# A change to a kernel

A Trainium2 kernel in raw Bass. Each change is traced through the code before it is run; then its result is given, and at the end why.

## The inputs

From the reference program:

~~~python
D_MODEL = 1024
BATCH = 1
SEQ = 256
DEPTH = 2
N_MEM = 256
D_FF = 2816
EPS = 1e-6
GLA_HEADS = 4
GLA_DK = D_MODEL // 2 // GLA_HEADS
GLA_DV = D_MODEL // GLA_HEADS
GLA_GATE_RANK = 16
GLA_GATE_TAU = 16.0
GLA_CHUNK = 64
MLA_HEADS = 8
MLA_Q_RANK = 384
MLA_KV_RANK = 256
MLA_NOPE = 128
MLA_ROPE = 64
MLA_DV = 128
ROPE_BASE = 10000.0
Q_BLOCK = 128
MEM_HEADS = 4
MEM_DH = 128
MEM_Q_WIDTH = MEM_HEADS * MEM_DH
MIX_WIDTH = D_MODEL + MEM_Q_WIDTH
GLA_WIDTHS = (GLA_HEADS * GLA_DK, GLA_HEADS * GLA_DK, GLA_HEADS * GLA_DV,
              GLA_GATE_RANK, GLA_HEADS * GLA_DV, MEM_Q_WIDTH)
GLA_IN = sum(GLA_WIDTHS)
GLA_SPLITS = tuple(int(c) for c in np.cumsum(GLA_WIDTHS)[:-1])
MLA_WIDTHS = (MLA_Q_RANK, MLA_KV_RANK, MLA_ROPE, MEM_Q_WIDTH)
MLA_IN = sum(MLA_WIDTHS)
MLA_SPLITS = tuple(int(c) for c in np.cumsum(MLA_WIDTHS)[:-1])
N_GLA = (DEPTH + 1) // 2
N_MLA = DEPTH // 2
HEAD_DIM = 64
N_TOK_HEADS = 12
N_KV_HEADS = 3
GQA_GROUP = N_TOK_HEADS // N_KV_HEADS
def setup_inputs(seed=0):
    out = dict(first_inputs(seed))
    for name, value in second_inputs(seed + 1).items():
        if name != "x":
            out[name + "_2"] = value
    return out
def setup_inputs(seed=0):
    import zlib
    import numpy as np
    out = dict(_drawn_inputs(seed))
    spreads = {}
    factors = {'ffn1_norm': 2.892,
     'ffn2_norm': 3.92,
     'mem_norm': 8.0,
     'memq_norm': 8.0,
     'memk_norm': 8.0,
     'gla_out_norm': 4.428,
     'mla_q_norm': 8.0,
     'mla_kv_norm': 7.179,
     'mla_qn_norm': 8.0,
     'mla_qr_norm': 8.0,
     'mla_kn_norm': 8.0,
     'mla_kr_norm': 8.0,
     'mem_norm_g_2': 6.487,
     'g_mix_post_2': 20.883,
     'attn_sink_2': 64.0,
     'qk_norm_g_2': 38.906,
     'g_ffn_pre_2': 10.334,
     'g_ffn_post_2': 22.27}
    for name, (base, spread) in spreads.items():
        noise = np.random.default_rng([zlib.crc32(name.encode()), seed]).standard_normal(out[name].shape)
        drawn = base * np.exp(spread * noise) if base else spread * noise
        out[name] = __import__('jax').numpy.asarray(drawn.astype(out[name].dtype))
    for name, factor in factors.items():
        out[name] = (out[name] * factor).astype(out[name].dtype)
    return out
~~~

## The kernel

This version passes the check below. Parts that the changes do not touch are left out, as marked.

~~~python
from contextlib import ExitStack
import numpy as np
import concourse.bass as bass
from concourse import mybir
ALU = mybir.AluOpType
ACT = mybir.ActivationFunctionType
F32 = mybir.dt.float32
F32R = mybir.dt.float32r
U32 = mybir.dt.uint32
AX_X = mybir.AxisListType.X
P = 128
S = 256
TT = S // P
D = 1024
KD = D // P
FF = 2816
CH = FF // P
UNIT = 1024
EPS = 1e-6
NB = 4
RAW, RING, LEAD = 3, 6, 4
DRAIN = 3
BESIDE = {1: (0, 4), 2: (4, 6), 3: (6, 8)}
AHEAD = 3
GH, GDK, GDV, GC, GTAU, GRANK = 4, 128, 256, 64, 16.0, 16
MH, NOPE, ROPE, MDV, QR, KVR = 8, 128, 64, 128, 384, 256
XH, XD = 4, 128
CW = QR + KVR + ROPE
QH, KH, HD = 12, 3, 64
QW, KW, MW = QH * HD, KH * HD, 4 * HD
INW = QW + 2 * KW + MW
QKW = QW + KW
AXIAL = np.concatenate([np.arange(0, 16), np.arange(32, 48), np.arange(16, 32), np.arange(48, 64)])
ORDER_GLA = list(range(12))
ORDER_MLA = [8, 9, 10, 11] + list(range(8))
# ... lines 36 to 41 stand in the diff
MASKED = -1e30
HALF = [slice(0, 512), slice(512, D)]
def rotation(pos, dims, theta):
    inv = (1.0 / theta ** (np.arange(0, dims, 2, dtype=np.float32) / np.float32(dims))).astype(np.float32)
    ang = pos.astype(np.float32)[:, None] * inv[None, :]
# ... lines 47 to 55 left out
    cc, sc = rotation(pos % 64, HD // 2, 10000.0)
# ... lines 57 to 84 left out
def statistics():
    s = []
    for i in range(2):
        s += [(f"ffn1{i}", "fold", 2, D), (f"mem{i}", "fold", 2, D), (f"mix{i}", "fold", 2, D)]
# ... lines 89 to 93 left out
                  ("qn", "dve", TT * MH, NOPE), ("qr", "dve", TT * MH, ROPE)]
        s += [(f"ffn2{i}", "fold", 2, D)]
    s += [("mem2", "fold", 2, D)]
    for b in range(2):
# ... lines 98 to 106 stand in the diff
        at[name] = (n + 1, index[who], who, col, cols, mean)
        col += cols
    return at, col
STAT, STAT_W = statistics()
SQUARED = {name: TT * (n + 1) for n, name in enumerate(("memq0", "memq1", "memk1", "kn", "qn", "qr", "bq"))}
# ... lines 112 to 132 left out
class Pack:
    def __init__(self, w):
        self.w, self.units, self.turn = w, [], {}
    def rows(self, m, per=1):
# ... lines 137 to 160 left out
    def ffn(self, name, *_, **__):
        n = int(name[-1])
        if name.startswith("ffn"):
            a = name[:4]
            gate, up, down = (self.w[f"{a}_w_{x}"][n] for x in ("gate", "up", "down"))
        else:
            gate, up = self.w["w_gate_up_2"][n][:, :FF], self.w["w_gate_up_2"][n][:, FF:]
            down = self.w["w_down_2"][n]
# ... lines 169 to 183 left out
        self.wo, self.order = self.w["w_out"][0], ORDER_GLA
# ... lines 185 to 196 left out
        self.wo, self.order = self.w["w_out"][1], ORDER_MLA
    def gqa(self, b):
        w = self.w["w_in_2"][b]
        if b == 1:
            heads = w[:, :QKW].reshape(D, QH + KH, HD)[:, :, AXIAL]
# ... lines 202 to 206 left out
        self.wo, self.order = self.w["w_o_2"][b], ORDER_GQA
# ... lines 208 to 213 left out
def build(nc, units, x_in, mem_in, mem2_in, const_in, gain_in, row_in, alpha_in, out):
    NU = units.shape[0]
    with ExitStack() as ctx:
        def sb(name, shape, dt=F32):
            return ctx.enter_context(nc.sbuf_tensor(name, shape, dt))
        def sem(name):
            return ctx.enter_context(nc.semaphore(name))
        ps = ctx.enter_context(nc.psum_tensor("ps", [P, 8, 512], F32))
        ps_y = ps[:, 0:4, :].rearrange("p (t j) c -> p t (j c)", t=TT)
        raw = sb("raw", [P, RAW, UNIT])
        whi = sb("whi", [P, RING, UNIT], F32R)
        wlo = sb("wlo", [P, RING, UNIT], F32R)
        x = sb("x", [P, KD, S])
        rows = sb("rows", [P, TT, D])
        junk = sb("junk", [P, QR])
        acts = sb("acts", [P, 16, 2, S], F32R)
        act_hi, act_lo = acts[:, :, 0, :], acts[:, :, 1, :]
        sil = sb("sil", [P, 2, S])
        hid = sb("hid", [P, 2, S])
        hid_hi = sb("hid_hi", [P, 2, S], F32R)
        hid_lo = sb("hid_lo", [P, 2, S], F32R)
# ... lines 235 to 253 left out
        sums = sb("sums", [P, STAT_W])
        means = sb("means", [P, STAT_W])
        rstd = sb("rstd", [P, STAT_W])
        minus_sink = sb("minus_sink", [P, QH])
        minus_half = sb("minus_half", [P, 32])
# ... lines 259 to 269 left out
        def stat(name, t=rstd):
            _, _, _, col, cols, _ = STAT[name]
            return t[:, col:col + cols]
        raw_landed = [sem(f"raw_landed{n}") for n in range(RAW)]
        x_landed = [sem(f"x_landed{n}") for n in range(BANKS)]
# ... lines 275 to 280 left out
        unit_used = sem("unit_used")
        pool_step = sem("pool_step")
        ss_act = sem("ss_act")
        ss_dve = sem("ss_dve")
        mean_ready = sem("mean_ready")
        rstd_ready = sem("rstd_ready")
# ... lines 287 to 296 left out
        mean_cols = sem("mean_cols")
        spread_done = sem("spread_done")
        inv_ready = sem("inv_ready")
        q_out = sem("q_out")
# ... lines 301 to 306 stand in the diff
        turned = sem("turned")
        turn_hi = sem("turn_hi")
        turn_taken = sem("turn_taken")
        evac_act = sem("evac_act")
        evac_dve = sem("evac_dve")
        x_ready = sem("x_ready")
# ... lines 313 to 316 left out
        sum_done = sem("sum_done")
# ... lines 318 to 350 left out
        G_Q, G_K, G_A, G_B, G_C, G_QI, G_KJ, G_QX, G_KD, G_V = (1024 * n for n in range(10))
# ... lines 352 to 370 left out
        b_tab = at_arena(B_TAB, 512).rearrange("p (q n t c) -> p q n t c", q=2, n=4, t=TT)
        square_q = probT[:].rearrange("p k t s -> p (k t s)").rearrange("p (t n) -> p t n", t=TT)
        b_p, b_qT, b_kT = arena3(B_P, TT, INW), arena3(B_QT, QH // 2, S), arena3(B_KT, KH, S)
        b_kd = at_arena(B_KD, TT * KH * 2 * HD).rearrange("p (t k e d) -> p t k e d", t=TT, k=KH, e=2)
# ... lines 375 to 382 stand in the diff
            return a.unsqueeze(1).to_broadcast([P, 2, S])
        def peeled_chunks(m):
            return 8 if m == 0 else 4
        def memory_gain(m):
# ... lines 387 to 391 left out
        def memory_jobs(i):
            return [dict(q=[qmT[:, h, t * P:(t + 1) * P] for t in range(TT)], k=kmT[:, h, :], more=None,
                         v=[vm[:, t, h * XD:(h + 1) * XD] for t in range(TT)],
                         rows=(0, XD), kt=(ORDER_GLA, ORDER_MLA)[i].index(8 + h), causal=False, mask=None, sink=None,
# ... lines 396 to 407 left out
        def gqa_jobs(b):
            jobs = []
            memory = []
            for h in range(4):
                r = slice(64 * (h % 2), 64 * (h % 2) + 64)
                memory.append(dict(q=[qmT[r, h // 2, t * P:(t + 1) * P] for t in range(TT)],
                                 k=kmT[r, 2 * b + h // 2, :], more=None,
                                 v=[vm[:, t, b * 256 + h * HD:b * 256 + (h + 1) * HD] for t in range(TT)],
                                 rows=(r.start, HD), kt=ORDER_GQA.index(QH // 2 + h // 2), causal=False, mask=None, sink=None,
                                 rms=None))
            for h in range(QH):
                r, g = slice(64 * (h % 2), 64 * (h % 2) + 64), h // (QH // KH)
                jobs.append(dict(q=[b_qT[r, h // 2, t * P:(t + 1) * P] for t in range(TT)], k=b_kT[r, g, :],
                                 more=None, v=[b_p[:, t, QKW + g * HD:QKW + (g + 1) * HD] for t in range(TT)],
                                 rows=(r.start, HD), kt=ORDER_GQA.index(h // 2), causal=False,
# ... lines 423 to 447 left out
        def turn_tiles(src, n, width=P):
            return [[src[:, t, k * width:(k + 1) * width] for t in range(TT)] for k in range(n)]
        @block.sync
        def _(sp):
            def load(u, slot):
                sp.dma_start(raw[:, slot, :], units[u]).then_inc(raw_landed[slot], 16)
# ... lines 454 to 464 left out
            with sp.Fori(1, loops + 1) as i:
                for k in range(RING):
                    sp.wait_ge(lo_ready, i * RING + (k - RAW + 1))
                    sp.dma_start(raw[:, k % RAW, :],
                                 units[bass.ds(i * RING + k, 1)].rearrange("o p c -> p (o c)")
                                 ).then_inc(raw_landed[k % RAW], 16)
            for u in range((loops + 1) * RING, NU):
                sp.wait_ge(lo_ready, u - RAW + 1)
                load(u, u % RAW)
            for b in range(BANKS):
                sp.wait_ge(x_ready, KD * (XS - 1) + 2 * (b + 1))
                sp.dma_start(out[:, 2 * b:2 * b + 2, :], x[:, 2 * b:2 * b + 2, :]).then_inc(out_landed, 16)
            sp.wait_ge(out_landed, 16 * BANKS)
        @block.gpsimd
        def _(pool):
            nc.gpsimd.memset(ones[:], 1.0).then_inc(half_ready, 1)
# ... lines 481 to 487 stand in the diff
                        if b > 0:
                            if b > 1:
                                pool.wait_ge(pool_step, self.steps)
                            nc.gpsimd.tensor_tensor(sq[:, 0], sq[:, 0], sq[:, b], ALU.add).then_inc(pool_step, 1)
                            self.steps += 1
                    pool.wait_ge(pool_step, self.steps)
                    nc.gpsimd.tensor_tensor(fold[:, slot, :], sq[:, 0, 0:S], sq[:, 0, S:2 * S], ALU.add
                                            ).then_inc(fold_ready, 1)
                    self.squares += BANKS
                steps = 0
                def root(self, name):
                    n, index, _, col, cols, _ = STAT[name]
                    pool.wait_ge(mean_cols, index)
                    nc.gpsimd.tensor_tensor(rstd[:, col:col + cols], means[:, col:col + cols],
                                            minus_half[:, 0:cols], ALU.pow).then_inc(rstd_ready, 1)
                def stats(self, *names):
                    for name in names:
                        n, index, who, col, cols, mean = STAT[name]
                        self.means += 1
                        pool.wait_ge(ss_act if who == "act" else ss_dve, index)
                        nc.gpsimd.tensor_scalar(means[:, col:col + cols], sums[:, col:col + cols], 1.0 / mean, EPS,
                                                ALU.mult, ALU.add).then_inc(mean_ready, 1)
                        pool.wait_ge(mean_ready, self.means)
                        nc.gpsimd.tensor_tensor(rstd[:, col:col + cols], means[:, col:col + cols],
                                                minus_half[:, 0:cols], ALU.pow).then_inc(rstd_ready, 1)
                        if name in QUERY_SCALE:
                            pool.wait_ge(rstd_ready, n)
                            if name == "qn":
                                nc.gpsimd.tensor_tensor(decay[:], stat(name, means), stat(name), ALU.mult
                                                        ).then_inc(ratio_ready, 1)
                                pool.wait_ge(ratio_ready, 1)
                            nc.gpsimd.tensor_scalar(stat(name, means), stat(name), QUERY_SCALE[name][1], None,
                                                    ALU.mult).then_inc(scale_ready, 1)
                        if name == "qr":
                            pool.wait_ge(rstd_ready, n)
                            nc.gpsimd.tensor_tensor(stat(name), stat(name), decay[:], ALU.mult
                                                    ).then_inc(ratio_ready, 1)
                def load_memory(self, src):
                    pool.dma_start(mem_x, src).then_inc(mem_landed, 16)
# ... lines 527 to 538 left out
                def ffn(self, name, _g, _k, end, m=None, low=None):
                    self.squares += BANKS
                    self.root(name)
                    self.spreads += 1
                    if m == 0:
                        for n in range(BANKS):
                            pool.wait_ge(lo_ready, 6 + 2 * n)
                            pool.dma_start(mem_x[:, 2 * n:2 * n + 2, :], mem_in[:, 2 * n:2 * n + 2, :]
                                           ).then_inc(mem_landed, 16)
                    if m is not None:
                        self.folded(1)
# ... lines 550 to 556 stand in the diff
                    pool.wait_ge(inv_ready, self.spreads)
                    q = at_arena(G_Q, 1024).rearrange("p (h s) -> p h s", h=GH)
                    nc.gpsimd.tensor_tensor(q, q, inv_rms.unsqueeze(1).to_broadcast([P, GH, S]), ALU.mult
                                            ).then_inc(q_scaled, 1)
                    self.stats("memq0")
# ... lines 562 to 579 left out
                def rotate_queries(self):
# ... lines 581 to 594 left out
                    tt(v[:, :, :, 1, :], c, d, ALU.add).then_inc(rotated, 1)
# ... lines 596 to 602 left out
        def _(act):
            class Stages:
                u = used = 0
                g = th = 0
                xs = gu = jobs = steps = junked = ea = hs = folds = normeds = sums_ = 0
# ... lines 608 to 611 left out
                def projected(self, n):
                    self.used += n
                    act.wait_ge(unit_used, self.used)
                def split(self, n):
                    for _ in range(n):
# ... lines 617 to 620 left out
                        if u >= RING:
                            act.wait_ge(unit_used, u - RING + 1)
                        nc.scalar.activation(whi[:, u % RING, :], raw[:, u % RAW, :], ACT.Copy).then_inc(hi_ready, 1)
                        self.u += 1
                def take_hi(self, gains, dst):
                    for pair in pairs(list(enumerate(gains))):
                        self.g += 1
                        act.wait_ge(turned, self.g)
                        for n, (k, col) in enumerate(pair):
                            src = ps[:, 6 + (self.g - 1) % 2, n * S:(n + 1) * S]
                            scale = 1.0 if col is None else gain[:, col:col + 1]
                            ins = nc.scalar.activation(act_hi[:, dst + k, :], src, ACT.Copy, scale=scale)
                        ins.then_inc(turn_hi, 1)
                def squares(self, name, src):
                    for t, s_ in enumerate(src):
                        n, col = STAT[name][1], STAT[name][3]
                        self.square(s_, sums[:, col + t:col + t + 1], t == len(src) - 1)
                def square(self, src, total_, last):
# ... lines 639 to 643 left out
                    if last:
                        act.wait_ge(junked, self.junked)
                        nc.scalar.nop().then_inc(ss_act, 1)
                def high(self, src, at, k):
                    nc.scalar.activation(act_hi[:, k, :], src, ACT.Copy, scale=gain[:, at:at + 1]).then_inc(norm_hi, 1)
                def x_tile(self, k):
                    if self.xs:
                        act.wait_ge(x_ready, KD * (self.xs - 1) + k + 1)
# ... lines 652 to 655 left out
                def bank_squares(self, src, here):
                    if self.folds:
                        act.wait_ge(fold_ready, self.folds)
                    self.folds += 1
                    for b in range(BANKS):
                        here(b)
                        nc.scalar.activation(sq[:, b], src(b), ACT.Square).then_inc(square_ready, 1)
# ... lines 663 to 672 left out
                def take(self, dsts):
                    for pair in pairs(dsts):
                        self.g += 1
                        act.wait_ge(turned, self.g)
                        for n, (d, col) in enumerate(pair):
                            src = ps[:, 6 + (self.g - 1) % 2, n * S:(n + 1) * S].rearrange("p (t s) -> p t s", t=TT)
                            scale = 1.0 if col is None else gain[:, col:col + 1]
                            ins = nc.scalar.activation(d, src, ACT.Copy, scale=scale)
                        ins.then_inc(turn_taken, 1)
                def evacuate(self, units_, dst, banks, name):
                    self.projected(units_)
                    act.wait_ge(rstd_ready, STAT[name][0])
                    nc.scalar.activation(dst[:, 0, :], filled(banks[0], dst.shape[-1]), ACT.Copy,
                                         scale=stat(name)[:, 0:1]).then_inc(evac_act, 1)
# ... lines 687 to 710 left out
                def ffn(self, name, g, k, end, m=None, low=None):
# ... lines 712 to 720 left out
                    def raise_hi(u, i):
                        act.wait_ge(raw_landed[u % RAW], i * (16 * RING // RAW) + 16 * (u // RAW + 1))
                        act.wait_ge(unit_used, i * RING + (u - RING + 1))
                        nc.scalar.activation(whi[:, u % RING, :], raw[:, u % RAW, :], ACT.Copy).then_inc(hi_ready, 1)
                    def chunk(c, i, splits):
                        n, bank = self.gu + c + 1, 4 + 2 * (c % 2)
                        act.wait_ge(unit_used, i * RING + (U0 + (2 * (c + 1) if c < 3 else 3 * c)))
# ... lines 728 to 735 left out
                        if c >= 2:
                            act.wait_ge(unit_used, i * RING + (U0 + 3 * c + 1))
                        nc.scalar.activation(hid_hi[:, c % 2, :], hid[:, c % 2, :], ACT.Copy).then_inc(hid_hi_ready, 1)
# ... lines 739 to 749 left out
                    with act.Fori(0, (CH - peeled - 2) // 2) as i:
                        for c in (peeled, peeled + 1):
                            chunk(c, i, (0, 1, 2))
                    chunk(CH - 2, 0, left(CH - 2, (0, 1, 2)))
                    chunk(CH - 1, 0, left(CH - 1, (0, 1)))
                    self.u = U0 + 3 * CH + LEAD
                    self.used += 3 * CH
                    self.gu += CH
                    self.end(end)
                def end(self, end):
                    self.xs += 1
# ... lines 761 to 778 stand in the diff
                    self.end(end)
                def gla(self):
                    act.wait_ge(params_landed, 48)
                    self.split(7)
                    act.wait_ge(gla_dve, 2)
# ... lines 784 to 789 left out
                    nc.scalar.activation(at_arena(G_Q, 1024), ps[:, 0:2, :].rearrange("p a b -> p (a b)"), ACT.Copy,
                                         scale=GDK ** -0.5).then_inc(q_out, 1)
                    self.split(2)
                    act.wait_ge(gla_dve, 3)
                    last = at_arena(G_B, 1024).rearrange("p (m c) -> p m c", c=GC)[:, :, GC - 1]
                    nc.scalar.activation(decay[:], last, ACT.Exp, scale=1 / GTAU)
                    for dst, src, sc in ((G_QI, G_A, 1), (G_KJ, G_A, -1), (G_QX, G_B, 1), (G_KD, G_C, 1)):
                        nc.scalar.activation(at_arena(dst, 1024), at_arena(src, 1024), ACT.Exp,
                                             scale=sc / GTAU).then_inc(gla_act, 1)
# ... lines 799 to 822 left out
                def mla(self):
# ... lines 824 to 840 left out
                    act.wait_ge(ss_dve, STAT["memq1"][1])
# ... lines 842 to 847 left out
                    act.wait_ge(ss_dve, STAT["kn"][1])
# ... lines 849 to 853 left out
                    act.wait_ge(ss_dve, STAT["memk1"][1])
# ... lines 855 to 884 left out
                def pair_attention(self, jobs):
                    n, base = len(jobs) // 2, self.pairs
                    for s in range(n + 4):
# ... lines 888 to 895 left out
                        if 1 <= s <= n:
# ... lines 897 to 900 left out
                            for e in range(2):
# ... lines 902 to 904 left out
                                for t in range(TT):
                                    scale = HD ** -0.5 if job["rms"] is None else query_scale(job)[:, t:t + 1]
                                    ins = nc.scalar.activation(prob[:, j, t, :], ps[:, j, t * S:(t + 1) * S], ACT.Exp,
                                                               scale=scale, bias=top[:, j, t:t + 1],
                                                               accum_out=total[:, j, t:t + 1])
# ... lines 910 to 914 left out
                def attention(self, jobs, beside={}):
                    n, base = len(jobs), self.jobs
                    for s in range(n + 5):
                        if 1 <= s <= n:
                            j, job = s - 1, jobs[s - 1]
                            act.wait_ge(top_ready, base + j + 1)
                            for t in range(TT):
# ... lines 922 to 924 left out
                                src = scores_of(job, j, t)
                                scale = HD ** -0.5 if job["rms"] is None else query_scale(job)[:, t:t + 1]
# ... lines 927 to 956 left out
        def _(dve):
            V = nc.vector
            class Stages:
# ... lines 960 to 1011 left out
                def mean(self, name, bank):
                    _, _, _, col, cols, mean = STAT[name]
# ... lines 1014 to 1036 left out
                def evacuate(self, units_, dst, banks, name):
                    self.projected(units_)
                    dve.wait_ge(rstd_ready, STAT[name][0])
# ... lines 1040 to 1055 left out
                def square_sums(self, name, src, heads, width, tmp):
                    n, _, _, col, cols, _ = STAT[name]
# ... lines 1058 to 1062 left out
                def scale_heads(self, name, src, dst, heads, width):
                    n, _, _, col, cols, _ = STAT[name]
                    dve.wait_ge(rstd_ready, n)
# ... lines 1066 to 1098 left out
                def ffn(self, name, g, k, end, m=None, low=None):
# ... lines 1100 to 1104 left out
                    def lower(u, i):
                        dve.wait_ge(hi_ready, i * RING + (u + 1))
                        V.tensor_tensor(wlo[:, u % RING, :], raw[:, u % RAW, :], whi[:, u % RING, :].bitcast(F32),
                                        ALU.subtract).then_inc(lo_ready, 1)
                    def chunk(c, i, splits):
                        n, bank, both = self.gu + c + 1, 4 + 2 * (c % 2), gate_up_rms[:, c % 2]
                        dve.wait_ge(lows_out, i * 2 + n)
                        V.tensor_tensor(both, ps[:, bank:bank + 2, 0:S], both, ALU.add).then_inc(added_up, 1)
# ... lines 1113 to 1144 left out
                    chunk(CH - 1, 0, left(CH - 1, (0, 1)))
                    self.u = U0 + 3 * CH + LEAD
                    self.gu += CH
                    self.used += 3 * CH
                    self.end(end, low)
                def summed(self, b):
                    dve.wait_ge(*((sum_done, (BANKS - 1) * self.xs - BANKS + 2 + b) if b < BANKS - 1
                                  else (unit_used, self.used)))
                def end(self, end, low=None):
                    self.xs += 1
                    if self.xs == 1:
                        for b in range(BANKS):
# ... lines 1157 to 1170 stand in the diff
                            if low is not None and k >= 2:
                                self.low(x[:, k - 2, :], low + k - 2, k - 2)
                        if low is not None:
                            for k in range(KD - 2, KD):
                                self.low(x[:, k, :], low + k, k)
                    else:
                        for b in range(BANKS):
                            self.summed(b)
                            V.scalar_tensor_tensor(out=bank_of(x, b), in0=ps[:, b, :],
                                                   scalar=0.5 if end == "half" else 1.0, in1=bank_of(x, b),
                                                   op0=ALU.mult, op1=ALU.add).then_inc(x_ready, 2)
                def out(self, n, end):
# ... lines 1183 to 1185 left out
                def gla(self):
# ... lines 1187 to 1213 left out
                    end = bc[:, :, GC - 1:GC].to_broadcast([P, 4 * GH, GC])
# ... lines 1215 to 1270 left out
                    n, _, _, col, _, _ = STAT["gla"]
                    dve.wait_ge(rstd_ready, n)
# ... lines 1273 to 1285 left out
                def rotate(self, v, tables, tmp, before_write=None):
                    heads, half = v.shape[2], v.shape[4]
# ... lines 1288 to 1515 left out
        def _(pe):
            T = nc.tensor
            class Stages:
                u = g = ea = xs = gu = jobs = row_sets = diags = spreads = folds = his = outs = 0
                turned_away = False
                owner = {}
                def unit(self):
                    u = self.u
                    pe.wait_ge(lo_ready, u + 1)
                    self.u += 1
                    return u % RING
# ... lines 1527 to 1549 left out
                def columns_of_fold(self, slot, bank):
                    self.folds += 1
                    pe.wait_ge(fold_ready, self.folds)
# ... lines 1553 to 1558 left out
                def spread(self, bank):
# ... lines 1560 to 1562 left out
                    T.matmul(ps[:, bank, 0:S], ones[:], diag, start=True, stop=True).then_inc(spread_done, 1)
# ... lines 1564 to 1580 left out
                def bank_free(self, b):
                    if b < BANKS and self.xs and not self.turned_away:
                        pe.wait_ge(x_ready, KD * (self.xs - 1) + 2 * (b + 1))
                    if b in self.owner:
                        pe.wait_ge(*self.owner[b])
                def row_tile(self, kts, k, width, banks, per):
# ... lines 1587 to 1591 left out
                    hi, lo = (a[:, kt, :] for a in (act_hi, act_lo))
# ... lines 1593 to 1610 left out
                    if k % per == per - 1 or k == n - 1:
                        ins.then_inc(unit_used, 1)
                def norm_beside_keys(self, name, g, k, m):
# ... lines 1614 to 1622 left out
                    pe.wait_ge(mean_cols, STAT[name][1])
# ... lines 1624 to 1630 left out
                def sum_unit(self, slot, hi, lo, first, last):
                    for b in range(BANKS):
                        for d in range(2):
                            w = slice((2 * b + d) * P, (2 * b + d + 1) * P)
                            o = ps[:, b, d * S:(d + 1) * S]
                            T.matmul(o, wlo[:, slot, w], hi, start=first and d == 0, stop=False)
                            T.matmul(o, whi[:, slot, w], hi, start=False, stop=False)
                            ins = T.matmul(o, whi[:, slot, w], lo, start=False, stop=last and d == 1)
                        if last and b < BANKS - 1:
                            ins.then_inc(sum_done, 1)
                    ins.then_inc(unit_used, 1)
                def sum_rows(self, slot, hi, lo, first, last):
                    for t in range(TT):
                        q = slice(t * P, (t + 1) * P)
                        for n, w in enumerate(HALF):
                            o = ps_y[:, t, w]
                            T.matmul(o, hi[:, q], wlo[:, slot, w], start=first, stop=False)
                            T.matmul(o, hi[:, q], whi[:, slot, w], start=False, stop=False)
                            ins = T.matmul(o, lo[:, q], whi[:, slot, w], start=False, stop=last)
# ... lines 1650 to 1655 stand in the diff
                    sum_unit = self.sum_rows if end.startswith("fpost") else self.sum_unit
                    def columns(slot, bank):
                        for k in range(KD):
                            w = slice(k * P, (k + 1) * P)
                            T.matmul(ps[:, bank, :], whi[:, slot, w], acts[:, k].rearrange("p e s -> p (e s)"),
                                     start=k == 0, stop=False)
                        for k in range(KD):
                            w = slice(k * P, (k + 1) * P)
                            ins = T.matmul(ps[:, bank, 0:S], wlo[:, slot, w], act_hi[:, k, :], start=False,
                                           stop=k == KD - 1)
                        ins.then_inc(unit_used, 1)
                    def first_chunk():
# ... lines 1668 to 1679 left out
                        for turn_ in ((0,), (1,)) if alone else ((0, 1),):
                            if alone and turn_ == (1,):
                                pe.wait_ge(lo_ready, U0 + 2)
                            for hi in (True, False):
                                for k in range(KD):
                                    if turn_[0] == 0:
                                        pe.wait_ge(norm_hi if hi else norm_lo, his + k + 1)
                                    for n in turn_:
                                        ins = part(n, k, hi)
                                        if not hi and k == KD - 1:
                                            ins.then_inc(unit_used, 1)
                        self.his += KD
                    def gate(c, u, i):
                        pe.wait_ge(lo_ready, i * RING + (u + 1))
                        if c >= 2:
                            pe.wait_ge(added_up, i * 2 + (gu + c - 1))
                        columns(u % RING, 4 + 2 * (c % 2))
# ... lines 1697 to 1707 stand in the diff
                    up(1, U0 + 3, 0)
                    self.spread(0)
                    gate(2, U0 + 4, 0)
                    up(2, U0 + 5, 0)
                    pe.wait_ge(inv_ready, self.spreads)
                    down(0, 0, first=True)
                    gate(3, U0 + 7, 0)
                    up(3, U0 + 8, 0)
                    down(1, 0)
                    with pe.Fori(0, (CH - 4) // 2) as i:
                        for c in (4, 5):
# ... lines 1719 to 1726 stand in the diff
                def end(self, end):
                    self.xs += 1
# ... lines 1729 to 1752 stand in the diff
                    self.all_taken()
                    def features(out_):
                        slot = self.unit()
                        for k in range(KD):
                            w = slice(k * P, (k + 1) * P)
                            T.matmul(out_, whi[:, slot, w], act_hi[:, k, :], start=k == 0, stop=False)
                            T.matmul(out_, whi[:, slot, w], act_lo[:, k, :], start=False, stop=False)
                            ins = T.matmul(out_, wlo[:, slot, w], act_hi[:, k, :], start=False, stop=k == KD - 1)
                        ins.then_inc(unit_used, 1)
                    pe.wait_ge(inv_ready, self.spreads)
                    features(ps[:, 7, 0:S])
                    for b in range(BANKS):
# ... lines 1765 to 1836 left out
                def mla(self):
# ... lines 1838 to 1840 left out
                    pe.wait_ge(mean_cols, STAT["mix1"][1])
# ... lines 1842 to 1874 left out
                def gqa(self, b):
                    def heads():
# ... lines 1877 to 2013 left out
    rows = np.concatenate([w["mla_qr_norm"].ravel(), w["mla_kr_norm"].ravel(), w["qk_norm_g_2"][0][:, AXIAL].ravel(),
                           w["attn_sink_2"].ravel()])[None]
# ... lines 2016 to 2029 left out
~~~

## The check

Each version is built for the chip and then run in the instruction-level simulator with its race detector on. The run must end, and the outputs must be finite and agree with the reference within bounds. A version can fail by a data race, a semaphore race, a deadlock, NaN or inf, wrong values, a read of memory that it has not written, or a refusal by the build. The simulator fills memory that was never written with NaN and refuses most reads of bytes that still belong to an earlier tile.

## Change 1, to the kernel above

~~~diff
--- before.py
+++ after.py
@@ -36,6 +36,7 @@
 ORDER_GQA = [6, 7] + list(range(6))
 WIDE, CROSSED = ((0, 1), (2, 3)), ((4, 5), (0, 1))
 NARROW, LOWER, MIDDLE = ((4,), (5,)), ((0,), (1,)), ((2,), (3,))
+TURNED, TURNED_AWAY = (6, 7, 0, 1), (4, 5, 6, 7)
 BANKS = 4
 MEM_SLOT = 8
 MEMORY = range(MEM_SLOT, MEM_SLOT + KD)
@@ -98,9 +99,9 @@
         s += [(f"pre{b}", "fold", 2, D)]
         if b == 1:
             s += [("bk", "dve", TT * KH, HD), ("bq", "dve", TT * QH, HD)]
-        s += [(f"post{b}{t}", "act", 1, D) for t in range(TT)]
+        s += [(f"post{b}{t}", "act", 1 + t, 1) for t in range(TT)]
         s += [(f"fpre{b}", "fold", 2, D)]
-        s += [(f"fpost{b}{t}", "act", 1, D) for t in range(TT)]
+        s += [(f"fpost{b}{t}", "act", 1 + t, 1) for t in range(TT)]
     at, col, index = {}, 0, {"act": 0, "dve": 0, "fold": 0}
     for n, (name, who, cols, mean) in enumerate(s):
         index[who] += 1
@@ -301,6 +302,7 @@
         k_out = sem("k_out")
         q_scaled = sem("q_scaled")
         sum_squared = sem("sum_squared")
+        half_squared = sem("half_squared")
         sum_out = sem("sum_out")
         sum_out_act = sem("sum_out_act")
         sum_turned = sem("sum_turned")
@@ -375,8 +377,8 @@
         mem_x = arena3(A_MEM, KD, S)
         post_rows = arena3(0, TT, D)
         def turned_sum(k, end):
-            b = k % BANKS + (BANKS if end == "fpost0" else 0)
-            return ps[:, b, (k // BANKS) * S:(k // BANKS + 1) * S]
+            b = (TURNED_AWAY if end == "fpost0" else TURNED)[k // 2]
+            return ps[:, b, (k % 2) * S:(k % 2 + 1) * S]
         def bank_of(a, b):
             return a[:, 2 * b:2 * b + 2].rearrange("p k s -> p (k s)")
         def doubled(a):
@@ -481,7 +483,7 @@
             nc.gpsimd.memset(minus_half[:], -0.5).then_inc(half_ready, 1)
             pool.wait_ge(half_ready, 2)
             class Stages:
-                means = folds = squares = heads = 0
+                means = folds = squares = heads = halves = 0
                 def folded(self, slot):
                     for b in range(BANKS):
                         pool.wait_ge(square_ready, self.squares + b + 1)
@@ -550,7 +552,17 @@
                     self.end(end)
                 def end(self, end):
                     if end.startswith(("post", "fpost")):
-                        self.stats(*(f"{end}{t}" for t in range(TT)))
+                        self.stats(f"{end}0")
+                        _, index, _, col, _, _ = STAT[f"{end}1"]
+                        self.halves += 1
+                        pool.wait_ge(half_squared, self.halves)
+                        nc.gpsimd.tensor_scalar(means[:, col:col + 1], sums[:, col:col + 1], 1.0, EPS,
+                                                ALU.mult, ALU.add).then_inc(mean_ready, 1)
+                        self.means += 1
+                        pool.wait_ge(mean_ready, self.means)
+                        pool.wait_ge(ss_act, index)
+                        nc.gpsimd.tensor_scalar(rstd[:, col:col + 1], sums[:, col + 1:col + 2], means[:, col:col + 1],
+                                                -0.5, ALU.add, ALU.pow).then_inc(rstd_ready, 1)
                 def gla(self):
                     self.stats("memk0")
                     pool.wait_ge(q_out, 1)
@@ -761,18 +773,25 @@
                     if end.startswith(("post", "fpost")):
                         if self.folds:
                             act.wait_ge(fold_ready, self.folds)
+                        col = [STAT[f"{end}{t}"][3] for t in range(TT)]
+                        act.wait_ge(sum_done, (BANKS - 1) * self.xs - 1)
+                        self.mean_square(rows[:, 0, :], ps_y[:, 0, :], col[0])
+                        nc.scalar.nop().then_inc(ss_act, 1)
+                        act.wait_ge(sum_done, (BANKS - 1) * self.xs)
+                        self.mean_square(rows[:, 1, HALF[0]], ps_y[:, 1, HALF[0]], col[1])
+                        nc.scalar.nop().then_inc(half_squared, 1)
+                        act.wait_ge(unit_used, self.used)
+                        self.mean_square(rows[:, 1, HALF[1]], ps_y[:, 1, HALF[1]], col[1] + 1)
+                        nc.scalar.nop().then_inc(ss_act, 1)
                         for t in range(TT):
-                            col = STAT[f"{end}{t}"][3]
-                            act.wait_ge(*((sum_done, (BANKS - 1) * self.xs - BANKS + 3) if t == 0
-                                          else (unit_used, self.used)))
-                            nc.scalar.activation(rows[:, t, :], ps_y[:, t, :], ACT.Square,
-                                                 accum_out=sums[:, col:col + 1]).then_inc(sum_squared, 1)
-                            self.sums_ += 1
-                            act.wait_ge(sum_squared, self.sums_)
-                            nc.scalar.nop().then_inc(ss_act, 1)
-                        act.wait_ge(rstd_ready, STAT[f"{end}1"][0])
-                        nc.scalar.activation(post_rows[:, 1, HALF[1]], ps_y[:, 1, HALF[1]], ACT.Copy,
-                                             scale=stat(f"{end}1")).then_inc(sum_out_act, 1)
+                            act.wait_ge(rstd_ready, STAT[f"{end}{t}"][0])
+                            nc.scalar.activation(post_rows[:, t, HALF[1]], ps_y[:, t, HALF[1]], ACT.Copy,
+                                                 scale=stat(f"{end}{t}")[:, 0:1]).then_inc(sum_out_act, 1)
+                def mean_square(self, dst, src, col):
+                    nc.scalar.activation(dst, src, ACT.Square, scale=D ** -0.5, accum_out=sums[:, col:col + 1]
+                                         ).then_inc(sum_squared, 1)
+                    self.sums_ += 1
+                    act.wait_ge(sum_squared, self.sums_)
                 def out(self, n, end):
                     self.split(n - AHEAD)
                     self.used += n
@@ -1157,14 +1176,14 @@
                             dve.wait_ge(x_landed[b], 16)
                     if end.startswith(("post", "fpost")):
                         for t in range(TT):
-                            w = slice(0, D) if t == 0 else HALF[0]
                             dve.wait_ge(rstd_ready, STAT[f"{end}{t}"][0])
-                            V.tensor_scalar(post_rows[:, t, w], ps_y[:, t, w], stat(f"{end}{t}"), None, ALU.mult
-                                            ).then_inc(sum_out, 1)
+                            V.tensor_scalar(post_rows[:, t, HALF[0]], ps_y[:, t, HALF[0]], stat(f"{end}{t}")[:, 0:1], None,
+                                            ALU.mult).then_inc(sum_out, 1)
                         at = GAIN_AT["g_mix_post_2" if end.startswith("post") else "g_ffn_post_2"] + 8 * int(end[-1])
                         for k in range(KD):
-                            self.turns += 1
-                            dve.wait_ge(sum_turned, self.turns)
+                            if k % 2 == 0:
+                                self.turns += 1
+                                dve.wait_ge(sum_turned, self.turns)
                             V.scalar_tensor_tensor(out=x[:, k, :], in0=turned_sum(k, end), scalar=gain[:, at + k:at + k + 1],
                                                    in1=x[:, k, :],
                                                    op0=ALU.mult, op1=ALU.add).then_inc(x_ready, 1)
@@ -1650,6 +1669,19 @@
                             if last and (t, n) != (1, 1):
                                 ins.then_inc(sum_done, 1)
                     ins.then_inc(unit_used, 1)
+                def last_rows(self, units_):
+                    for t in range(TT):
+                        q = slice(t * P, (t + 1) * P)
+                        for n, w in enumerate(HALF):
+                            o = ps_y[:, t, w]
+                            for slot, hi, lo in units_:
+                                T.matmul(o, hi[:, q], wlo[:, slot, w], start=False, stop=False)
+                                T.matmul(o, hi[:, q], whi[:, slot, w], start=False, stop=False)
+                                ins = T.matmul(o, lo[:, q], whi[:, slot, w], start=False, stop=slot == units_[-1][0])
+                                if (t, n) == (1, 1):
+                                    ins.then_inc(unit_used, 1)
+                            if (t, n) != (1, 1):
+                                ins.then_inc(sum_done, 1)
                 def ffn(self, name, g, k_, end, m=None, low=None):
                     self.evacuated()
                     U0, gu = self.u, self.gu
@@ -1697,11 +1729,13 @@
                     def up(c, u, i):
                         pe.wait_ge(lo_ready, i * RING + (u + 1))
                         columns(u % RING, 5 + 2 * (c % 2))
-                    def down(c, i, first=False, last=False):
+                    def hidden(c, i):
                         u = U0 + (3 * c + 6 if c < CH - 2 else 2 * CH + c)
                         pe.wait_ge(hid_lo_ready, i * 2 + (gu + c + 1))
                         pe.wait_ge(lo_ready, i * RING + (u + 1))
-                        sum_unit(u % RING, hid_hi[:, c % 2, :], hid_lo[:, c % 2, :], first, last)
+                        return u % RING, hid_hi[:, c % 2, :], hid_lo[:, c % 2, :]
+                    def down(c, i, first=False, last=False):
+                        sum_unit(*hidden(c, i), first, last)
                     first_chunk()
                     gate(1, U0 + 2, 0)
                     self.columns_of_fold(0, 0)
@@ -1719,8 +1753,11 @@
                             gate(c, U0 + 3 * c - 2, i)
                             up(c, U0 + 3 * c - 1, i)
                             down(c - 2, i)
-                    down(CH - 2, 0)
-                    down(CH - 1, 0, last=True)
+                    if end.startswith("fpost"):
+                        self.last_rows([hidden(c, 0) for c in (CH - 2, CH - 1)])
+                    else:
+                        down(CH - 2, 0)
+                        down(CH - 1, 0, last=True)
                     self.u = U0 + 3 * CH
                     self.gu += CH
                     self.end(end)
@@ -1729,24 +1766,28 @@
                     if end.startswith(("post", "fpost")):
                         self.outs += 1
                         self.turned_away = end == "fpost0"
-                        pe.wait_ge(sum_out, TT * self.outs)
-                        for k in range(KD):
-                            if k == (BANKS if self.turned_away else BANKS - 1):
-                                pe.wait_ge(sum_out_act, self.outs)
-                            if k >= BANKS:
-                                pe.wait_ge(x_ready, KD * (self.xs - 1) + k - BANKS + 1)
-                            for t in range(TT):
+                        for t in range(TT):
+                            pe.wait_ge(sum_out, TT * (self.outs - 1) + t + 1)
+                            for k in range(KD):
+                                if k == KD // 2:
+                                    pe.wait_ge(sum_out_act, TT * (self.outs - 1) + t + 1)
                                 ins = T.transpose(turned_sum(k, end)[:, t * P:(t + 1) * P],
                                                   post_rows[:, t, k * P:(k + 1) * P], ident)
-                            ins.then_inc(sum_turned, 1)
+                                if t == TT - 1 and k % 2 == 1:
+                                    ins.then_inc(sum_turned, 1)
                 def out_tile(self, k):
+                    sum_unit = self.sum_rows if self.order is ORDER_GQA else self.sum_unit
+                    sum_unit(*self.head(k), k == 0, k == len(self.order) - 1)
+                def head(self, k):
                     if k in self.done:
                         pe.wait_ge(*self.done[k])
-                    sum_unit = self.sum_rows if self.order is ORDER_GQA else self.sum_unit
-                    sum_unit(self.unit(), act_hi[:, k, :], act_lo[:, k, :], k == 0, k == len(self.order) - 1)
+                    return self.unit(), act_hi[:, k, :], act_lo[:, k, :]
                 def out(self, n, end):
-                    for k in range(DRAIN, n):
+                    rows_last = end.startswith("post")
+                    for k in range(DRAIN, n - 2 if rows_last else n):
                         self.out_tile(k)
+                    if rows_last:
+                        self.last_rows([self.head(k) for k in (n - 2, n - 1)])
                     self.end(end)
                 def gla(self):
                     pe.wait_ge(params_landed, 48)
~~~

### Trace

1. The diff, in order.
- Constants: `TURNED = (6,7,0,1)` and `TURNED_AWAY = (4,5,6,7)`, banks for the transposed sums.
- `statistics`: `post{b}{t}` and `fpost{b}{t}` get `1 + t` columns and mean 1.
- New semaphore `half_squared`.
- `turned_sum`: bank by `k // 2`, half by `k % 2`.
- Pool `end`: `end0` through `stats`; `end1` from two partial sums.
- ACT `end`: three scaled squares, then copies of HALF[1] for both t.
- DVE `end`: HALF[0] for both t, with one `sum_turned` wait per pair of k.
- PE: `last_rows`, `hidden`, `head`, a t-outer transpose loop, and the `x_ready` waits removed.

2. Statistics columns. Each name still advances `index["act"]` by 1 and n by 1, so the `ss_act` and `rstd_ready` targets keep their numbering. `end1` owns col and col+1. ACT writes `sums` col (half 0) and col+1 (half 1). Pool writes `means[col]` and `rstd[col]`. Is the unwritten `rstd[col+1]` ever read? Both printed readers take `stat(...)[:, 0:1]`, so it is not. The three tables grow by 4 columns, 16 bytes per partition each. That is small growth, and the total cannot be formed from the printed lines.

3. Values. With `scale=D ** -0.5` = 1/32, each square is x²/1024, so the accumulator gives mean parts. `end0`: `sums * 1.0 + EPS`, then power -0.5. `end1`: `means[col] = s0 + EPS`, then `(s1 + means[col])` to -0.5. EPS enters once. The operand is a [P,1] fp32 pointer in SBUF plus an immediate. Pool touches no PSUM here.

4. Pool ordering. `self.means` rises once per `mean_ready` increment, so the wait before reading `means[col]` is exact. `sums[col]` is guarded by `half_squared`, which an ACT nop raises. Could that nop fire before the square lands? A nop is no completion signal by itself, but `mean_square` ends with `act.wait_ge(sum_squared, self.sums_)`, raised by the activation itself. The same wait covers both `ss_act` nops. `sums[col+1]` is read after `pool.wait_ge(ss_act, index)` for `end1`.

5. `last_rows` counts. For (t,n) = (0,0), (0,1), (1,0), `sum_done` rises once each; at (1,1) each unit raises `unit_used`. ACT at xs waits for 3xs-1 (banks 0 and 1 complete), 3xs (bank 2), then `unit_used` (bank 3). While ACT squares bank 2, PE can only be in bank 3. Every matmul has start=False, and the starts were issued at the first tile. Stop is tested by slot: consecutive units mod 6 differ, so only the last unit stops.

6. Does delaying the penultimate `unit_used` deadlock the feed? FFN, CH = 22: `hidden(21)` needs `hid_lo_ready`, hence ACT `chunk(21)`. That waits for `unit_used` U0+3·21 = U0+63 and U0+64. The latter is down(19), unit index 3·19+6 = 63, count 64, which is issued before `last_rows`. The pair is units 64 and 65. ACT finishes at u = U0+70, so its highest raise is U0+69, needing `unit_used` U0+69-6+1 = U0+64. It is already reached.

7. The same question in `out`, n = 8: tiles 3, 4, 5 go singly, then 6 and 7 together. Let E be the PE count after the stage. If the lead at the end is LEAD = 4, ACT's last split is E+3 and needs E-2, exactly the count before `last_rows`. This fits with nothing to spare. The entry computation of U0 in ffn is left out, but its closing line `self.u = U0 + 3 * CH + LEAD` shows the same lead convention.

8. Evacuation. DVE copies bank 0 into `post_rows[:,0,0:512]` after rstd of `end0`, and bank 2 after `end1`. ACT copies banks 1 and 3. The Trainium skill's PSUM page says two engines on one bank and quadrant collide even when both read. ACT squares banks 0 and 1 before `end0` is published; DVE reads bank 0 while ACT is on 2, 3 or 1. DVE reads bank 2 only after `ss_act` of `end1`, when all squares are done. No bank is shared in time.

9. Transposes. With outs = 1, t = 0: wait `sum_out` ≥ 1, k = 0..3 to banks 6, 6, 7, 7. At k = 4 wait `sum_out_act` ≥ 1, then k = 4..7 to banks 0, 0, 1, 1. Is bank 0 free? DVE's read is covered by `sum_out`. Bank 1 is covered by ACT's increment. Banks 2 and 3, perhaps still being read for t = 1, are untouched. t = 1 waits 2 and 2. On the last end (outs = 4) the values are 7, 7, 8, 8. Four `sum_turned` increments meet DVE's four waits. DVE reads bank 6 while PE writes bank 7, and so on. `sum_turned` now rises only after both tiles of a bank are written, so the removed `x_ready` waits, which kept PE from writing a bank's second tile while DVE read its first, protected a reuse that no longer occurs within the loop.

10. Are banks 6 and 7 idle when they are first written? FFN chunk 21 used 6 and 7; `hid_lo_ready` for it is waited on in `hidden`, and hid derives from both banks. In `out`, `head` waits `done[6]` and `done[7]` before the sums. Their entries are left out, but they must cover the high and low operands that are taken from PSUM.

11. The next stage after `post` or `fpost1`. `bank_free(0)` waits only for 2 tiles, yet bank 0 now holds k = 4, 5. Can PE overwrite it early? After `post` comes ffn: `first_chunk` uses chunk 0's banks 4 and 5, outside TURNED. It ends only after `norm_lo` at his+8, and DVE issues `self.low` for k = 7 behind all eight sums. Only then come `gate(1)` (bank 6) and `columns_of_fold(0, 0)` (bank 0). After `fpost1` only the output DMA follows, waiting on `x_ready`.

12. After `fpost0`, banks 0-3 are used without an `x_ready` wait. PE has by then waited `sum_out` and `sum_out_act` for both t, covering every ps_y reader. Banks 4-7 are released at x tiles 2, 4, 6, 8, against 5, 6, 7, 8 earlier. The removed PE wait reached only tile 4, so it was never the guard for these; the remaining guards had to reach at least the older numbers.

13. `post_rows[:,0,HALF[1]]` is now written by ACT instead of DVE. ACT has passed `unit_used` for every unit, so previous transposes and attention matmuls are finished.

14. Weighing: no printed line yields a fault. The riskiest accesses are the transposes into banks 6, 7, 0 and 1 without `bank_free`, closed by `hidden`/`head` before and by the full `norm_lo` wait in `first_chunk` after. Next is the zero-slack ring wait of step 7. Unseen owners and a possible clash of the name `head` leave some doubt. The forecast is a pass.

Verdict before the run: it passes the check (chance of passing: 82 in 100).

### Result

The version was refused by the build.

~~~text
AssertionError: tensor_scalar on nc.gpsimd: op0=add and op1=pow must each be one of bypass, add, subtract, mult, max, min, is_equal, is_gt, is_ge, is_le, is_lt, the Pool engine's TENSOR_SCALAR op set (neuron-cc: NCC_IXCG966 "Instruction engine check failed (Pool)"; a bit-vector op pair is a Vector-engine-only form there, NCC_IBIR766). not_equal and the bit-vector ops run on nc.vector.tensor_scalar; divide, pow, mod and abs_max on neither engine's tensor_scalar
  line 613, in _: model(Stages())
  line 132, in model: s.out(8, f"post{b}")
  line 609, in out: self.end(end)
  line 564, in end: nc.gpsimd.tensor_scalar(rstd[:, col:col + 1], sums[:, col + 1:col + 2], means[:, col:col + 1],
~~~

## Trying a fix

The build refuses the second `nc.gpsimd.tensor_scalar` that the change adds to Pool's `end`: `op0=add` is in Pool's op set, `op1=pow` is not. Line 564 is its first line; line 132 shows it reached from `s.out(8, f"post{b}")`. Step 3 checked only its arithmetic. The old path never asked for this: `stats` and `root` raise to -0.5 by `tensor_tensor` with `minus_half`, a form the passing kernel builds. A repair can split the sum from the power and put a completion wait between them. The free column `means[:, col + 1]`, owned by `end1`, can hold the sum, so `means[col]` stays intact. Both `post` and `fpost` use this one place; no other printed Pool `tensor_scalar` uses `ALU.pow`.

~~~diff
--- before.py
+++ after.py
@@ -562,6 +562,10 @@
                         pool.wait_ge(mean_ready, self.means)
                         pool.wait_ge(ss_act, index)
-                        nc.gpsimd.tensor_scalar(rstd[:, col:col + 1], sums[:, col + 1:col + 2], means[:, col:col + 1],
-                                                -0.5, ALU.add, ALU.pow).then_inc(rstd_ready, 1)
+                        nc.gpsimd.tensor_tensor(means[:, col + 1:col + 2], sums[:, col + 1:col + 2],
+                                                means[:, col:col + 1], ALU.add).then_inc(mean_ready, 1)
+                        self.means += 1
+                        pool.wait_ge(mean_ready, self.means)
+                        nc.gpsimd.tensor_tensor(rstd[:, col:col + 1], means[:, col + 1:col + 2],
+                                                minus_half[:, 0:1], ALU.pow).then_inc(rstd_ready, 1)
                 def gla(self):
                     self.stats("memk0")
~~~

Both new instructions use Pool `tensor_tensor` with operations the kernel already builds there, and `rstd_ready` still rises once. The extra `mean_ready` increment is matched by `self.means`; every printed wait on that semaphore is Pool's own. No space is added. The refusal came while Pool's program was being built, so the ACT, DVE and PE parts of the change are still unproven, mainly the ring wait without slack and the unseen bank owners. A pass is likelier than not. Chance of passing: 80 in 100.

The patched version passed the check.

The pass confirms that the sum and the power build apart and that the rest of change 1 holds in the check; nothing was run on a chip. The patch cures the fault and gives up only the single fused instruction. No run tested the new wait alone. The cause's "Step 3 checked only its arithmetic" is false: that step also checked operand places, "Pool touches no PSUM here." No further printed place needs mending.

## Why change 1 failed

The message gives the rule: each of the two operations of a Pool `tensor_scalar` must be in the set for that form, and the power is not in it; the message allows the power in VectorE's `tensor_scalar` no more than in Pool's. `root` and `stats`, which build, take the power in a Pool `tensor_tensor`, so an operation allowed in one form is not thereby allowed in another. The patched arithmetic stays (s0 + EPS + s1) to the power -0.5.

The trace in hindsight. Step 3 went wrong. It took the instruction's values and operand places as enough: "The operand is a [P,1] fp32 pointer in SBUF plus an immediate. Pool touches no PSUM here." It never asked whether the instruction form admits the power as its second operation.

The printed code gave a strong hint. Both existing roots spend a separate instruction against a constant tile, filled by `nc.gpsimd.memset(minus_half[:], -0.5)`. In `stats` a `tensor_scalar` with `ALU.mult, ALU.add` stands shortly before it, and the power is kept out of it. Every Pool `tensor_scalar` printed before the change uses only `mult` and `add`. That did not prove the rule, but it marked the new form as one to question.

Step 10 is also loose: it says the entries of `done` "must cover" the operands, which is a supposition. Step 14's "no printed line yields a fault" fell with step 3. The passing run shows no fault at the accesses that the step calls riskiest, as far as the check reaches. Step 5's "PE can only be in bank 3" is too strong: the first four transposes of t = 0 wait only for `sum_out`, which can rise before ACT has squared bank 2, so PE may by then be writing the first two banks of `TURNED` or `TURNED_AWAY`. Neither pair includes bank 2, so no collision follows.

To carry over. When a change gives an instruction an operation that no passing line has in that form on that engine, check that the form admits it, as the first operation or the second, apart from operand shapes and memories. A passing kernel that keeps a constant tile such as `minus_half` just for the power is a reason to ask.
